# A change to a kernel

A Trainium2 kernel in raw Bass. Each change is traced through the code before it is run; then its result is given, and at the end why.

## The inputs

From the reference program:

~~~python
D_MODEL = 1024
BATCH = 1
SEQ = 256
DEPTH = 2
HEAD_DIM = 64
POOL_WINDOWS = (2, 4, 8, 16)
POOL_GROUPS = 4
POOL_GROUP_DIM = 64
POOL_WIDTH = POOL_GROUPS * POOL_GROUP_DIM
DIFF_HEADS = 4
DIFF_V_DIM = 2 * HEAD_DIM
DIFF_QK_WIDTH = DIFF_HEADS * 2 * HEAD_DIM
DIFF_WIDTH = DIFF_HEADS * DIFF_V_DIM
SB_HEADS = 4
SB_WIDTH = SB_HEADS * HEAD_DIM
FOX_HEADS = 4
FOX_WIDTH = FOX_HEADS * HEAD_DIM
N_BRANCHES = 4
BRANCH_WIDTHS = (POOL_WIDTH, DIFF_WIDTH, SB_WIDTH, FOX_WIDTH)
MIX_WIDTH = POOL_WIDTH + DIFF_WIDTH + SB_WIDTH + FOX_WIDTH
IN_SPLITS = (POOL_WIDTH,
             DIFF_QK_WIDTH, DIFF_QK_WIDTH, DIFF_WIDTH,
             SB_WIDTH, SB_WIDTH, SB_WIDTH,
             FOX_WIDTH, FOX_WIDTH, FOX_WIDTH, FOX_HEADS,
             N_BRANCHES * D_MODEL)
D_IN = sum(IN_SPLITS)
D_FF = -(-(8 * D_MODEL) // (3 * 256)) * 256
Q_BLOCK = 128
ROPE_THETA = 10000.0
NORM_EPS = 1e-6
kernel_name = 'hybrid_gated_parallel_mixers'
_drawn_inputs = setup_inputs
def setup_inputs(seed: int = 0) -> dict:
    key = jax.random.key(seed)
    ks = jax.random.split(key, 22)
    branch_row_scale = jnp.concatenate(
        [jnp.full((w,), w ** -0.5, jnp.float32) for w in BRANCH_WIDTHS])[:, None]
    return {
        'x': _normal(ks[0], (BATCH, SEQ, D_MODEL), 1.0),
        'attn_norm': 1.0 + _normal(ks[1], (DEPTH, D_MODEL), 0.02),
        'ffn_norm': 1.0 + _normal(ks[2], (DEPTH, D_MODEL), 0.02),
        'w_in': _normal(ks[3], (DEPTH, D_MODEL, D_IN), D_MODEL ** -0.5),
        'b_gate': _normal(ks[4], (DEPTH, N_BRANCHES, D_MODEL), 0.1),
        'b_forget': 3.0 + _normal(ks[5], (DEPTH, FOX_HEADS), 0.5),
        'pool_w': _normal(ks[6], (DEPTH, POOL_GROUPS, POOL_GROUP_DIM, POOL_GROUP_DIM), POOL_GROUP_DIM ** -0.5),
        'pool_scale': 1.0 + _normal(ks[7], (DEPTH, POOL_WIDTH), 0.02),
        'diff_q_norm': 1.0 + _normal(ks[8], (DEPTH, HEAD_DIM), 0.02),
        'diff_k_norm': 1.0 + _normal(ks[9], (DEPTH, HEAD_DIM), 0.02),
        'diff_subln': 1.0 + _normal(ks[10], (DEPTH, DIFF_V_DIM), 0.02),
        'lam_q1': _normal(ks[11], (DEPTH, HEAD_DIM), 0.1),
        'lam_k1': _normal(ks[12], (DEPTH, HEAD_DIM), 0.1),
        'lam_q2': _normal(ks[13], (DEPTH, HEAD_DIM), 0.1),
        'lam_k2': _normal(ks[14], (DEPTH, HEAD_DIM), 0.1),
        'fox_q_norm': 1.0 + _normal(ks[15], (DEPTH, HEAD_DIM), 0.02),
        'fox_k_norm': 1.0 + _normal(ks[16], (DEPTH, HEAD_DIM), 0.02),
        'w_branch': _normal(ks[17], (DEPTH, MIX_WIDTH, D_MODEL), 1.0) * branch_row_scale,
        'w_out': _normal(ks[18], (DEPTH, D_MODEL, D_MODEL), D_MODEL ** -0.5),
        'w_ffn_up': _normal(ks[19], (DEPTH, D_MODEL, 2 * D_FF), D_MODEL ** -0.5),
        'w_ffn_down': _normal(ks[20], (DEPTH, D_FF, D_MODEL), D_FF ** -0.5),
    }
def setup_inputs(seed=0):
    import zlib
    import numpy as np
    out = dict(_drawn_inputs(seed))
    spreads = {}
    factors = {'ffn_norm': 3.148,
     'pool_scale': 4.962,
     'diff_q_norm': 5.343,
     'diff_k_norm': 5.142,
     'diff_subln': 5.259,
     'lam_q1': 2.732,
     'lam_q2': 2.81,
     'lam_k2': 2.675,
     'fox_q_norm': 8.0,
     'fox_k_norm': 8.0}
    for name, (base, spread) in spreads.items():
        noise = np.random.default_rng([zlib.crc32(name.encode()), seed]).standard_normal(out[name].shape)
        drawn = base * np.exp(spread * noise) if base else spread * noise
        out[name] = __import__('jax').numpy.asarray(drawn.astype(out[name].dtype))
    for name, factor in factors.items():
        out[name] = (out[name] * factor).astype(out[name].dtype)
    return out
~~~

## The kernel

This version passes the check below. Parts that the changes do not touch are left out, as marked.

~~~python
import math
from contextlib import ExitStack
import numpy as np
import concourse.bass as bass
from concourse import mybir
F32 = mybir.dt.float32
F32R = mybir.dt.float32r
BF16 = mybir.dt.bfloat16
I32 = mybir.dt.int32
ALU = mybir.AluOpType
ACT = mybir.ActivationFunctionType
AX_X = mybir.AxisListType.X
# ... lines 13 to 16 left out
D = 1024
# ... lines 18 to 23 left out
OFF = dict(u=0, dq=256, dk=768, dv=1280, sq=1792, sv=2304, fk=2816, f=3328, gate=3332)
# ... lines 25 to 29 left out
ITEMS = [
    ("dq", "w_in", [(OFF["dq"], 512)], KD),
    ("ss", "w_in", [(OFF["sq"], 512)], KD),
    ("dk", "w_in", [(OFF["dk"], 512)], KD),
    ("svfq", "w_in", [(OFF["sv"], 512)], KD),
    ("fkfv", "w_in", [(OFF["fk"], 512)], KD),
    ("dv", "w_in", [(OFF["dv"], 512)], KD),
# ... lines 37 to 57 left out
        if name == ("out", 0):
            units += [(n, 0), (n, 2), (n + 1, 0), (n + 1, 2), (n, 4), (n, 6), (n + 1, 4), (n + 1, 6)]
            n += 2
        elif name == ("down", 0):
            for k in range(0, KF - 4, 2):
                units += [(n, k), (n + 1, k)]
            units += [(n, KF - 4), (n, KF - 2), (n + 1, KF - 4), (n + 1, KF - 2)]
            n += 2
        else:
            units += [(n, k) for k in item_k(n)[::2]]
            n += 1
    return units
UNITS = plan_units()
U = len(UNITS)
FIRST = {}
for _u, (_n, _k) in enumerate(UNITS):
    FIRST.setdefault(ITEMS[_n][0], _u)
LAST = {ITEMS[_n][0]: _u for _u, (_n, _k) in enumerate(UNITS)}
GROUPS = {FIRST["dq"]: 4, LAST[("out", 1)] - 3: 4, FIRST[("ffg", 0)]: 4, U - 4: 4}
RAW = 6
NPARAM = 8 * HD + 2 * P + 7
RING = 5
WARM = 48
MASKS_AT = 12
AHEAD = 4
assert (OFF["gate"] + 8 * NC, U) == (7428, 144)
G0 = FIRST[("gate", 0)]
B0 = FIRST[("branch", 0, 0)]
O0 = FIRST[("out", 0)]
F0 = FIRST[("ffg", 0)]
JOBS = [("diff", h) for h in range(4)] + [("fox", p) for p in range(2)]
def timetable(*entries):
    table = {}
    for slot, stage, *args in entries:
        table.setdefault(slot, []).append((stage, *args))
    return table
MIXING_PE = [
    (9, "tr_ss"), (14, "sb_scores", 0), (18, "sb_sums", 0), (20, "sb_out", 0), (20, "sb_scores", 1), (23, "sb_sums", 1),
    (25, "sb_out", 1), (25, "scores", "diff", 0), (30, "tr_probs", "diff", 0), (30, "scores", "diff", 1),
    (30, "pv", "diff", 0), (35, "cum"), (35, "scores", "diff", 2), (35, "tr_probs", "diff", 1), (37, "scores", "diff", 3),
    (37, "pv", "diff", 1), (37, "tr_forget"), (39, "tr_probs", "diff", 2), (42, "pv", "diff", 2), (42, "tr_probs", "diff", 3),
    (42, "scores", "fox", 0), (42, "pv", "diff", 3), (47, "tr_probs", "fox", 0), (47, "scores", "fox", 1), (47, "pool_a"),
    (47, "pv", "fox", 0), (50, "pool_b"), (52, "tr_probs", "fox", 1), (56, "pv", "fox", 1), (68, "tr_merged", 0),
    (73, "tr_merged", 1)]
_PE = [(0, "tr_norm", "attn", 0, 1)] + MIXING_PE + [(F0, "tr_norm", "ffn", 0, 1)]
_PE.sort(key=lambda e: e[0])
PE_TIMETABLE = timetable(*_PE)
BIAS_AT = [G0 + 1 + 4 * g for g in range(8)]
PE_MID = {0: [("tr_norm", "attn", 1, 0), ("tr_norm", "attn", 1, 1)],
          F0 - 4: [("tr_norm", "ffn", 0, 0)],
          F0: [("tr_norm", "ffn", 1, 0), ("tr_norm", "ffn", 1, 1)]}
PE_NEXT = ("tr_norm", "attn", 0, 0)
def stage_parts(stage, *args):
    if stage == "tr_norm":
        which, t, b = args
        return [((stage, which, t, b), "ABTO"[2 * t + b])]
    if stage == "tr_ss":
        return [((stage, t), "TO"[t]) for t in range(TT)]
    if stage in ("cum", "pool_a", "pool_b", "tr_forget"):
        return [((stage,), "T")]
    if stage in ("sb_scores", "sb_sums"):
        return [((stage, args[0]), "AB")]
    if stage == "sb_out":
        return [((stage, args[0]), "O")]
    if stage == "scores":
        kind, h = args
        return [((stage, kind, h), "AB")]
    if stage == "tr_probs":
        return [((stage, *args), "T" if args[0] == "diff" else "TO")]
    if stage == "pv":
        return [((stage, *args), "O")]
    if stage == "tr_merged":
        return [((stage, args[0], t), ("AB", "TO")[args[0]][t]) for t in range(TT)]
    raise ValueError(stage)
STAGE_EVENTS = [e for e, _ in stage_parts(*PE_NEXT)]
for _u in range(U):
    for _s in PE_TIMETABLE.get(_u, []) + PE_MID.get(_u, []):
        STAGE_EVENTS += [e for e, _ in stage_parts(*_s)]
QUAD = 32
NQUAD = P // QUAD
# ... lines 138 to 150 stand in the diff
        SPREAD_AT.setdefault(_u + AHEAD + _a, []).append((("act", _p), _a))
# ... lines 152 to 159 stand in the diff
    (42, "softmax", "fox", 0), (46, "sigmoid", 0, 0), (46, "probs_evac", "fox", 0), (48, "softmax", "fox", 1),
    (48, "pool_evac_a"), (48, "sigmoid", 0, 1), (48, "sigmoid", 1, 0), (48, "sigmoid", 1, 1), (48, "pv_evac", "fox", 0),
    (49, "pool_evac_b"), (52, "probs_evac", "fox", 1), (53, "sigmoid", 2, 1), (53, "sigmoid", 2, 0), (55, "diff_evac", 1),
    (55, "diff_evac", 0), (56, "pv_evac", "fox", 1), (60, "sigmoid", 3, 0), (61, "sigmoid", 3, 1), (69, "merged_evac", 0),
# ... lines 164 to 176 stand in the diff
    (71, "merged_evac", 1)]
def evacuations(mixing, *branches):
    norms = [(0, "residual", "down", 1, 1), (0, "gain", "attn", 1, 1),
             (0, "norm_evac", "attn", 0, 0), (0, "norm_evac", "attn", 0, 1), (0, "squares", "attn", 0),
             (1, "norm_evac", "attn", 1, 0), (1, "norm_evac", "attn", 1, 1), (1, "squares", "attn", 1)]
    ffn = [(F0 - 3, "residual", "out", 0, 0), (F0 - 3, "gain", "ffn", 0, 0),
           (F0 - 3, "residual", "out", 0, 1), (F0 - 3, "gain", "ffn", 0, 1),
           (F0 - 1, "residual", "out", 1, 0), (F0 - 1, "gain", "ffn", 1, 0),
           (F0 - 1, "norm_evac", "ffn", 0, 0),
           (F0, "residual", "out", 1, 1), (F0, "gain", "ffn", 1, 1), (F0, "norm_evac", "ffn", 0, 1), (F0, "squares", "ffn", 0),
           (F0 + 1, "norm_evac", "ffn", 1, 0), (F0 + 1, "norm_evac", "ffn", 1, 1), (F0 + 1, "squares", "ffn", 1), (F0 + 2, "norm_ffn")]
    for p in range(NPAIR):
        ffn += [(FIRST[("ffu", p)], "ff_gate", p)]
    ffn += [(FF_DONE[NPAIR], "ff_gate", NPAIR)]
    for p, u in enumerate(FF_DONE):
        ffn += [(u, "ff_up", p), (FF_TURN[p], "act_turn", p), (FF_TURN[p] + 6, "act_evac", p)]
    ffn += [(U - 3, "residual", "down", 0, 0), (U - 3, "gain", "attn", 0, 0),
            (U - 3, "residual", "down", 0, 1), (U - 3, "gain", "attn", 0, 1),
            (U - 1, "residual", "down", 1, 0), (U - 1, "gain", "attn", 1, 0)]
    return sorted(norms + mixing + list(branches) + ffn, key=lambda e: e[0])
BRANCHES = [(LAST[("branch", _j, _n)] + 1, "branch", _j, _n) for _j in range(2) for _n in range(4)]
NORM_AHEAD = ("norm_evac", "attn", 0, 0)
ACT_ORDER = evacuations(MIXING_ACT)
DVE_ORDER = evacuations(MIXING_DVE, *BRANCHES)
ACT_TIMETABLE, DVE_TIMETABLE = timetable(*ACT_ORDER), timetable(*DVE_ORDER)
def evac_events(order):
    out = []
    for _, *s in order:
        if s[0] == "norm_evac":
            out += [("norm", *s[1:])]
        elif s[0] == "pool_evac_b":
            out += [("pool", 0), ("pool", 1)]
        elif s[0] == "sb_evac":
            out += [("sb", s[1])]
        elif s[0] == "pv_evac" and s[1] == "fox":
            out += [("fox", s[2])]
        elif s[0] == "diff_evac":
            out += [("diff", s[1])]
        elif s[0] == "merged_evac":
            out += [("merged", s[1], t) for t in range(TT)]
        elif s[0] == "act_evac":
            out += [("act", s[1], t) for t in range(TT)]
    return out
def constant_blocks():
    q = np.arange(P)
    key, col = q[:, None], q[None, :]
    blocks = {}
    blocks["ident"] = np.eye(P)
    blocks["causal"] = np.where(col > key, NEG, 0.0)
    blocks["strict_neg"] = np.where(key >= col, NEG, 0.0)
    blocks["minus_upto"] = (key <= col) * -1.0
    blocks["minus_from"] = (key >= col) * -1.0
    blocks["minus_ones"] = -np.ones((P, P))
    half = HD // 2
    inv = np.float32(10000.0) ** (-np.arange(half, dtype=np.float32) / np.float32(half))
    ang = np.arange(SEQ, dtype=np.float32)[:, None] * inv[None, :]
    cos, sin = np.cos(ang), np.sin(ang)
    cc = np.concatenate([cos, cos], 1).reshape(TT, P, HD)
    ss = np.concatenate([-sin, sin], 1).reshape(TT, P, HD)
    blocks["cos"] = cc.transpose(1, 0, 2).reshape(P, -1)
    blocks["sin"] = ss.transpose(1, 0, 2).reshape(P, -1)
    lam = [0.8 - 0.6 * math.exp(-0.3 * layer) for layer in range(DEPTH)]
    blocks["lam"] = np.tile(np.array(lam), (P, 1))
    blocks["one_minus_lam"] = np.tile(1.0 - np.array(lam), (P, 1))
    src, dst = np.arange(SEQ)[:, None], np.arange(SEQ)[None, :]
    assert REACH >= P + max(POOL_WINDOWS) - 1
    for g, w in enumerate(POOL_WINDOWS):
        band = ((src <= dst) & (src > dst - w)) / np.minimum(dst + 1, w) - (src == dst)
        blocks[f"band0_{g}"] = band[0:P, 0:REACH]
        blocks[f"band1_{g}"] = band[P:, P:]
    return {n: np.ascontiguousarray(b, dtype=np.float32) for n, b in blocks.items()}
def build(nc, x, attn_norm, ffn_norm, w_in, b_gate, w_branch, w_out, w_ffn_up, w_ffn_down, consts, params, turned_x, out):
    cblocks = constant_blocks()
    ccol, ncol = {}, 0
    for name, block in cblocks.items():
        ccol[name] = (ncol, block.shape[1])
        ncol += block.shape[1]
    first_band = ccol["band0_0"][0]
    weights = {"w_in": w_in, "w_branch": w_branch, "w_out": w_out, "w_up": w_ffn_up, "w_down": w_ffn_down}
    with ExitStack() as ctx:
# ... lines 257 to 277 left out
        x_sb = sb("x_sb", [P, TT, D])
        hT = [sb("hT_hi", [P, KD, SEQ], F32R, align=LINE), sb("hT_lo", [P, KD, SEQ], F32R, align=LINE)]
        wide = sb("wide", [P, TT, 4 * D])
        con = sb("con", [P, ncol])
        masks = sb("masks", [P, 3, P], BF16)
        sums = sb("sums", [P, 2, P], F32R)
        bias = sb("bias", [P, 2, NC])
        parameters = sb("parameters", [P, NPARAM])
        gains = parameters[:, 0:4 * HD].rearrange("p (n d) -> p n d", n=4)
        lamv = parameters[:, 4 * HD:8 * HD].rearrange("p (n d) -> p n d", n=4)
        poolw = parameters[:, 8 * HD:8 * HD + 2 * P].rearrange("p (n d) -> p n d", n=2)
        b_f, psc, subln = (parameters[:, 8 * HD + 2 * P + a:8 * HD + 2 * P + b] for a, b in ((0, 4), (4, 6), (6, 7)))
        ropeA = sb("ropeA", [P, 2, TT, HD])
        ropeB = sb("ropeB", [P, 2, TT, HD])
        small = sb("small", [P, 16])
        gsub, neglam, lam_e, lam_s = small[:, 7:8], small[:, 8:9], small[:, 9:11], small[:, 11:13]
        warm = sb("warm", [P, P], BF16)
        stat = sb("stat", [P, 80])
        eps_heads = sb("eps_heads", [P, TT])
        row_max = sb("row_max", [P, 4])
        inverse = sb("inverse", [P, 4])
        y_norm = {"attn": sb("y_attn", [P, TT]), "ffn": sb("y_ffn", [P, TT])}
        ssq = sb("ssq", [P, TT, 2])
        nmx = sb("nmx", [P, 4])
        den = sb("den", [P, 4])
        fg = sb("fg", [P, 5, 8])
        mixing = ExitStack()
        oT = [sb("oT_hi", [P, 10, SEQ], F32R, mixing, LINE), sb("oT_lo", [P, 10, SEQ], F32R, mixing, LINE)]
        queries = [sb(f"queries_{part}", [P, 4, SEQ], F32R, mixing, LINE) for part in ("hi", "lo")]
        keys = [sb(f"keys_{part}", [P, 4, SEQ], F32R, mixing) for part in ("hi", "lo")]
        qT = {"dq": queries, "dk": keys, "fq": queries, "fk": keys}
        sT = keys
        sticks = ExitStack()
        softplus = [sb(f"softplus_{part}", [P, 2, 384], F32R, sticks) for part in ("hi", "lo")]
        sticks.close()
        v_d = sb("v_d", [P, TT, 512], F32, mixing)
        fox_gained = sb("fox_gained", [P, TT, 512], F32, mixing)
        foxes = {"fq": fox_gained[:, :, 0:256], "fk": fox_gained[:, :, 256:512]}
        o_d = sb("o_d", [P, TT, 4, P], F32, mixing)
        v_s = sb("v_s", [P, TT, 256], F32, mixing)
        v_f = sb("v_f", [P, TT, 256], F32, mixing)
        forget_rows = sb("forget_rows", [P, P + 16], F32, mixing)
        forget_window = {(w, t): forget_rows[:, 8 * i + 4 * t:8 * i + 4 * t + P] for i, w in enumerate(("fq", "fk")) for t in range(TT)}
        forgets = {w: forget_rows[:, 8 * i:8 * i + P].rearrange("p (h r) -> p h r", h=4)[:, :, 0:8]
                   .rearrange("p h (t f) -> p t h f", t=TT) for i, w in enumerate(("fq", "fk"))}
        forgetsT = {"fq": queries[0][:, 2, :], "fk": keys[0][:, 2, :]}
        sb1 = sb("sb1", [P, 2, 384], F32, mixing)
        sb2 = sb("sb2", [P, 2, 384], F32, mixing)
        expd = sb2
        probs_room = sb("probs_room", [P, 1152], F32, mixing)
        probs_diff = probs_room[:, 0:384]
        probs_of = {"diff": [probs_diff[:, :]], "fox": [sb1[:, 0, :], sb1[:, 1, :]]}
        probsT = probs_room[:, 384:1152].rearrange("p (i q) -> p i q", i=2)
        mixing.close()
        ffn_area = ExitStack()
        aT = [sb("aT_hi", [P, KF, SEQ], F32R, ffn_area, LINE), sb("aT_lo", [P, KF, SEQ], F32R, ffn_area, LINE)]
        ffn_area.close()
        def scratch(t, n, width=512):
            return wide[:, t, 2048 + n * 512:2048 + n * 512 + width]
        XN, TA, TB, SQ = range(4)
        def xn(which, t):
            at, width = {"dq": (2048, 512), "dk": (0, 512), "fq": (512, 256), "fk": (768, 256), "fox": (512, 512)}[which]
            return wide[:, t, at:at + width]
        pool_u = [v_s[:, t, :] for t in range(TT)]
        pooledT = foxes["fq"][:, :, :]
        first_gain = wide[:, 0, 0:KD]
        first_x = wide[:, 0, KD:KD + KD * SEQ].rearrange("p (k q) -> p k q", k=KD)
        def hn(t):
            return wide[:, t, 0:D]
        gain_row = {"ffn": wide[:, 0, D:2 * D], "attn": wide[:, 1, D:2 * D]}
        def merged(t):
            return wide[:, t, 0:D]
        def ff_tmp(t, p, width):
            return wide[:, t, 2048 + 1024 * (p % 2):2048 + 1024 * (p % 2) + width]
        def quads(words):
            return words.rearrange("p (g t k q) -> p g t k q", g=NQUAD, t=TT, k=4)
        early = (quads(wide[:, 0, D:2 * D]), quads(wide[:, 1, D:2 * D]))
        late = (quads(v_d[:, :, :].rearrange("p t d -> p (t d)")), quads(o_d[:, :, :, :].rearrange("p t h d -> p (t h d)")))
        normed_place = (quads(wide[:, 0, 0:D]), quads(wide[:, 1, 0:D]))
        unused = (quads(o_d[:, :, :, :].rearrange("p t h d -> p (t h d)")), quads(probs_room[:, 0:D]))
        def turning(stage):
            kind = stage if isinstance(stage, str) else stage[0]
            blocks = FF_BLOCKS[stage[1]] if kind == "act" else 4
            return (*{"act": normed_place, "dq": unused, "dk": unused, "diff": late, "merged": late}.get(kind, early), blocks)
        def spread_columns(stage, t, blocks):
            return turning(stage)[1][:, :, t, blocks[0]:blocks[1], :].rearrange("p g k q -> p k g q")
        def by_quads(part, blocks, t):
            return part[:, blocks[0]:blocks[1], t * P:(t + 1) * P].rearrange("p k (g q) -> p k g q", g=NQUAD)
        def act_blocks(p):
            return 4 * p, 4 * p + FF_BLOCKS[p]
        def ff_act(t, p, width):
            return wide[:, t, 2560 + 1024 * (p % 2):2560 + 1024 * (p % 2) + width]
        def c(name):
            a, w = ccol[name]
            return con[:, a:a + w]
        bulk = ctx.enter_context(nc.psum_tensor("bulk", [P, 2, TT, NC], F32))
        bankAB = ctx.enter_context(nc.psum_tensor("bankAB", [P, 2, NC], F32))
        bankT = ctx.enter_context(nc.psum_tensor("bankT", [P, NC], F32))
        bankO = ctx.enter_context(nc.psum_tensor("bankO", [P, NC], F32))
        bank = {"A": bankAB[:, 0, :], "B": bankAB[:, 1, :], "T": bankT[:, :], "O": bankO[:, :]}
        y_attn, y_ffn = y_norm["attn"], y_norm["ffn"]
        def item_bank(layer, n, t):
            return bulk[:, (layer * NITEM + n) % 2, t, :]
        raw_loaded = [sem(f"raw_loaded{s}") for s in range(RAW)]
        hi_ready = signal("hi_ready", range(U))
        lo_ready = signal("lo_ready", range(U))
        unit_done = signal("unit_done", range(U))
        early_done = signal("early_done", EARLY)
        stage_done = signal("stage_done", STAGE_EVENTS, -2 * TT)
        lhs_hi = signal("lhs_hi", evac_events(ACT_ORDER), KD - 2 - 2 * TT)
        lhs_lo = signal("lhs_lo", evac_events(DVE_ORDER), KD - 2 * TT)
        warm_ready, bands_loaded = sem("warm_ready"), sem("bands_loaded")
        consts_loaded, params_loaded = sem("consts_loaded"), sem("params_loaded")
        x_loaded = [sem(f"x_loaded{t}") for t in range(TT)]
        turned_x_loaded = [sem(f"turned_x_loaded{e}") for e in range(KD // 2)]
        first_x_loaded, first_tile_hi = [sem(f"first_x_loaded{k}") for k in range(2)], sem("first_tile_hi")
        first_tile_loaded = [sem(f"first_tile_loaded{u}") for u in range(2)]
        first_tile_ready = sem("first_tile_ready")
        gain_loaded = {"attn": sem("attn_gain_loaded"), "ffn": sem("ffn_gain_loaded")}
        bias_loaded = [sem("bias_loaded0"), sem("bias_loaded1")]
        stored, last_sum = sem("stored"), sem("last_sum")
        all_but_last_done, last_columns_done = sem("all_but_last_done"), sem("last_columns_done")
        masks_ready, fills_ready = sem("masks_ready"), sem("fills_ready")
        act_step, vec_step, pool_step = sem("act_step"), sem("vec_step"), sem("pool_step")
        squares = signal("squares", [(w, t) for w in ("dq", "dk", "fq", "fk") for t in range(TT)])
        normed = signal("normed", [(w, t) for w in ("dq", "dk", "fox") for t in range(TT)])
        rotated = signal("rotated", [(w, t) for w in ("dq", "dk", "fq", "fk") for t in range(TT)])
        tables_ready = signal("tables_ready", ["rope"])
        u_ready = signal("u_ready", range(TT))
        forget_in = signal("forget_in", range(TT))
        forget_ln = signal("forget_ln", ["ln"])
        forget_out = signal("forget_out", ["softplus", "aug"])
        pooled = signal("pooled", ["pooled"])
        turned = [(w, t) for w in ("dq", "dk") for t in range(TT)] + ["fq", "fk"]
        qkT_ready = signal("qkT_ready", turned)
        forgetsT_ready = signal("forgetsT_ready", ["both"])
        qkT_hi = signal("qkT_hi", turned)
        sT_hi = signal("sT_hi", range(TT))
        ss_staged = signal("ss_staged", range(TT))
        sT_ready = signal("sT_ready", range(TT))
        sb_ln = signal("sb_ln", range(2))
        sb_sp = signal("sb_sp", range(2))
        sb_hi = signal("sb_hi", range(2))
        sb_lo = signal("sb_lo", range(2))
        sb_w = signal("sb_w", range(2))
        v_ready = signal("v_ready", [(v, t) for v in ("sv", "fv", "dv") for t in range(TT)])
        jobs = JOBS
        maxed = signal("maxed", jobs)
        exped = signal("exped", jobs)
        probs_ready = signal("probs_ready", jobs)
        probsT_ready = signal("probsT_ready", jobs)
        o_d_ready = signal("o_d_ready", range(4))
        o_sq = signal("o_sq", ["squares"])
        o_normed = signal("o_normed", ["normed"])
        lam_exp = signal("lam_exp", ["exp"])
        lam_sum = signal("lam_sum", ["sum", "lam"])
        gate_ready = signal("gate_ready", [(g, t) for g in range(8) for t in range(TT)])
        gate_open = signal("gate_open", [(n, t) for n in range(4) for t in range(TT)])
        gated = signal("gated", [(j, n, t) for j in range(2) for n in range(4) for t in range(TT)])
        summed = signal("summed", [(j, n) for j in range(2) for n in (1, 2)])
        merged_ready = signal("merged_ready", [(j, t) for j in range(2) for t in range(TT)])
        x_out = signal("x_out", [(t, j) for t in range(TT) for j in range(2)])
        x_down = signal("x_down", [(t, j) for t in range(TT) for j in range(2)])
        sumsq = {w: signal(f"sumsq_{w}", [(t, j) for t in range(TT) for j in range(2)]) for w in ("attn", "ffn")}
        hn_ready = {w: signal(f"hn_ready_{w}", [(t, j) for t in range(TT) for j in range(2)], -2 * TT if w == "attn" else 0) for w in ("attn", "ffn")}
        y_ready = {w: signal(f"y_ready_{w}", ["y"]) for w in ("attn", "ffn")}
        ff_sig = signal("ff_sig", [(p, t) for p in range(NPAIR + 1) for t in range(TT)])
        ff_gated = signal("ff_gated", [(p, t) for p in range(NPAIR + 1) for t in range(TT)])
        ff_ready = signal("ff_ready", [(p, t) for p in range(NPAIR + 1) for t in range(TT)])
        turned_stages = list(TURN_AT) + [("act", p) for p in range(NPAIR + 1)]
        spread_stages = [s for s in turned_stages if s not in BY_DRAM]
        block_turned = signal("block_turned", turned_stages)
        block_spread = signal("block_spread", spread_stages)
        rows_out = signal("rows_out", BY_DRAM)
# ... lines 452 to 474 left out
        def released_by(name, t):
            return {
                "dq": (normed, ("dq", t)), "pf": (u_ready, t), "dk": (normed, ("dk", t)), "ss": (ss_staged, t),
                "svfq": (squares, ("fq", t)), "fkfv": (squares, ("fk", t)), "dv": (v_ready, ("dv", t)),
# ... lines 479 to 484 left out
        def _(sp):
# ... lines 486 to 508 left out
            tiles = w_in[0, 2 * P:4 * P, OFF["dq"]:OFF["dq"] + NC].rearrange("(k p) n -> k p n", p=P)
# ... lines 510 to 519 left out
            for layer in range(DEPTH):
                for u in range(U):
# ... lines 522 to 541 left out
                    for stage, a in SPREAD_AT.get(u, ()):
                        turned, spread, blocks = turning(stage)
# ... lines 544 to 550 left out
                        for b in range(NQUAD):
                            sp.dma_start(spread[b * QUAD:(b + 1) * QUAD, a, :, 0:blocks, :],
                                         turned[a * QUAD:(a + 1) * QUAD, b, :, 0:blocks, :]).then_inc(block_spread, 16)
# ... lines 554 to 571 left out
        def _(pool):
# ... lines 573 to 585 left out
            for layer in range(DEPTH):
# ... lines 587 to 596 left out
                def rotate(which, t):
                    i = ("dq", "dk").index(which)
# ... lines 599 to 610 left out
                def fox_gain(which, t):
                    i = 2 + ("fq", "fk").index(which)
                    pool.wait_ge(normed, nth(normed, layer, ("fox", t)))
# ... lines 614 to 616 left out
                for which in ("dq", "dk"):
# ... lines 618 to 627 left out
                for j in range(2):
                    for n in range(1, 4):
                        for t in range(TT):
                            pool.wait_ge(gated, nth(gated, layer, (j, n, t)))
                            m = merged(t)[:, j * NC:(j + 1) * NC]
# ... lines 633 to 639 left out
        def _(act):
# ... lines 641 to 683 left out
            def qk_norm(layer, which):
                if which == "dk":
# ... lines 686 to 698 left out
            def qk_evac(layer, which):
# ... lines 700 to 721 left out
            def dv(layer):
                for t in range(TT):
                    wait_item(act, layer, "dv", t)
                    act.activation(v_d[:, t, :], item_bank(layer, ITEM_AT["dv"], t), ACT.Copy, scale=y_attn[:, t:t + 1]) \
# ... lines 726 to 731 left out
            def sb_logs(layer, pair):
# ... lines 733 to 738 left out
            def sb_split(layer, pair):
                act.wait_ge(sb_sp, nth(sb_sp, layer, pair))
                act.activation(softplus[0][:, :, :], sb2[:, :, :], ACT.Copy).then_inc(sb_hi, 1)
            def sb_weights(layer, pair):
                act.wait_ge(stage_done, nth(stage_done, layer, ("sb_sums", pair)))
                act.activation(sb1[:, :, :], bankAB[:, :, 0:384], ACT.Exp).then_inc(sb_w, 1)
            def sb_evac(layer, pair):
                act.wait_ge(stage_done, nth(stage_done, layer, ("sb_out", pair)))
                lhs_part(layer, ("sb", pair), oT[0][:, 6 + pair, :], bank["O"][:, 0:SEQ])
            def svfq(layer):
                act.wait_ge(normed, nth(normed, layer, ("dk", 1)))
                fox_staged(layer, "fq", "svfq", 256, v_s)
            def fkfv(layer):
                fox_staged(layer, "fk", "fkfv", 0, v_f)
            def fox_evac(layer, which):
                wait_spread(act, layer, "fox")
                at = 2 * ("fq", "fk").index(which)
                for t in range(TT):
                    last = act.activation(by_quads(qT[which][0], (0, 2), t), spread_columns("fox", t, (at, at + 2)), ACT.Copy)
# ... lines 758 to 762 left out
            def softmax(layer, kind, h):
# ... lines 764 to 772 left out
            def probs_evac(layer, kind, h):
                act.wait_ge(stage_done, nth(stage_done, layer, ("tr_probs", kind, h)))
                ins = act.activation(probsT[:, 0, :], bank["T"][:, 0:384], ACT.Copy)
                if kind == "fox":
                    ins = act.activation(probsT[:, 1, :], bank["O"][:, 0:384], ACT.Copy)
                ins.then_inc(probsT_ready, 1)
            def pv_evac(layer, kind, h):
                if kind == "fox":
                    act.wait_ge(stage_done, nth(stage_done, layer, ("pv", kind, h)))
                    lhs_part(layer, ("fox", h), oT[0][:, 8 + h, :], bank["O"][:, 0:SEQ])
            def diff_evac(layer, t):
                wait_spread(act, layer, "diff")
                lhs_part(layer, ("diff", t), by_quads(oT[0], (2, 6), t), spread_columns("diff", t, (0, 4)), gsub)
# ... lines 786 to 789 left out
            def merged_evac(layer, j):
                for t in range(TT):
                    act.wait_ge(stage_done, nth(stage_done, layer, ("tr_merged", j, t)))
                    lhs_part(layer, ("merged", j, t), hT[0][:, 4 * j:4 * j + 4, t * P:(t + 1) * P],
# ... lines 794 to 810 left out
            stages = dict(residual=nothing, gain=nothing, squares=row_squares, norm_ffn=nothing, norm_evac=norm_evac,
                          qk_norm=qk_norm, lambda_sums=lambda_sums, lambdas=nothing, pf=pf, sb_split=sb_split, maxima=nothing,
                          sb_mask=nothing, fox_norm=nothing,
                          fox_forget=fox_forget, qk_evac=qk_evac, cum_evac=nothing, pool_evac_a=pool_evac_a,
                          pool_evac_b=pool_evac_b, ss=ss, ss_evac=ss_evac, sb_logs=sb_logs, svfq=svfq,
                          sb_weights=sb_weights, sb_evac=sb_evac, forget_evac=forget_evac, fox_evac=fox_evac, fkfv=fkfv, dv=dv,
                          softmax=softmax, probs_evac=probs_evac, pv_evac=pv_evac, diff_norm=nothing,
                          diff_evac=diff_evac, gate=nothing, sigmoid=sigmoid, branch=nothing,
                          merged_evac=merged_evac, ff_gate=ff_gate, ff_up=nothing, turn=nothing, act_turn=nothing, act_evac=act_evac)
# ... lines 820 to 822 left out
            act.dma_start(raw[:, 0, 0, :], w_in[0, 0:P, OFF["dq"]:OFF["dq"] + NC]).then_inc(first_tile_loaded[0], 16)
            act.dma_start(raw[:, 0, 1, :], w_in[0, P:2 * P, OFF["dq"]:OFF["dq"] + NC]).then_inc(raw_loaded[0], 16)
# ... lines 825 to 838 left out
            for g in range(DEPTH * U):
                layer, u = divmod(g, U)
                for stage, *args in ACT_TIMETABLE.get(u, ()):
# ... lines 842 to 856 left out
        def _(vec):
# ... lines 858 to 922 left out
            def head_sums(layer, which):
                for t in range(TT):
                    vec.wait_ge(squares, nth(squares, layer, ("fk" if which == "fox" else which, t)))
# ... lines 926 to 934 left out
            def head_norm(layer, which):
                heads, n = 8, TT * 8
                if which != "dq":
# ... lines 938 to 943 left out
                rsqrt(n + TT if which == "dq" else n)
                for t in range(TT):
                    src = xn("fox", t) if which == "fox" else item_bank(layer, ITEM_AT[which], t)
# ... lines 947 to 949 left out
                if which == "dq":
                    vec.tensor_copy(y_attn[:, :], y_[:, n:n + TT]).then_inc(y_ready["attn"], 1)
                    vec.wait_ge(y_ready["attn"], nth(y_ready["attn"], layer, "y"))
            def qk_norm(layer, which):
                head_norm(layer, which)
            def fox_norm(layer):
                head_norm(layer, "fox")
# ... lines 957 to 998 left out
            def sb_mask(layer, pair):
# ... lines 1000 to 1002 left out
            def sb_split(layer, pair):
# ... lines 1004 to 1006 left out
            def qk_evac(layer, which):
# ... lines 1008 to 1011 left out
            def fox_evac(layer, which):
                vec.wait_ge(qkT_hi, nth(qkT_hi, layer, which))
                at = 2 * ("fq", "fk").index(which)
                for t in range(TT):
                    high, low = (by_quads(part, (0, 2), t) for part in qT[which])
                    last = vec.tensor_tensor(low, spread_columns("fox", t, (at, at + 2)), high.bitcast(F32), ALU.subtract)
# ... lines 1018 to 1027 left out
            def sb_evac(layer, pair):
                lhs_rest(layer, ("sb", pair), oT[1][:, 6 + pair, :], bank["O"][:, 0:SEQ], oT[0][:, 6 + pair, :])
            def maxima(layer, kind, h):
# ... lines 1031 to 1036 left out
            def softmax(layer, kind, h):
# ... lines 1038 to 1044 left out
                if kind == "diff":
# ... lines 1046 to 1055 left out
                else:
                    for i in range(2):
                        vec.tensor_scalar(probs_of["fox"][i][:, 0:256], expd[:, i, 0:256], r[:, i:i + 1], None, ALU.mult)
                        last = vec.tensor_scalar(probs_of["fox"][i][:, 256:384], expd[:, i, 256:384],
                                                 r[:, 2 + i:3 + i], None, ALU.mult)
                last.then_inc(probs_ready, 1)
            def pv_evac(layer, kind, h):
                if kind == "diff":
# ... lines 1064 to 1066 left out
                else:
                    lhs_rest(layer, ("fox", h), oT[1][:, 8 + h, :], bank["O"][:, 0:SEQ], oT[0][:, 8 + h, :])
# ... lines 1069 to 1081 left out
            def diff_evac(layer, t):
                vec.wait_ge(lhs_hi, nth(lhs_hi, layer, ("diff", t)))
                src = spread_columns("diff", t, (0, 4))
# ... lines 1085 to 1106 left out
            def merged_evac(layer, j):
                for t in range(TT):
                    lhs_rest(layer, ("merged", j, t), hT[1][:, 4 * j:4 * j + 4, t * P:(t + 1) * P],
# ... lines 1110 to 1126 left out
            def turn_blocks(layer, stage, ready, event, source):
                vec.wait_ge(ready, nth(ready, layer, event))
                turned, _, blocks = turning(stage)
                for t in range(TT):
                    last = vec.transpose(turned[:, :, t, 0:blocks, :].rearrange("p g k q -> p k g q"),
                                         source(t).rearrange("p (k g q) -> p k g q", g=NQUAD, q=QUAD))
                last.then_inc(block_turned, 1)
            def turn(layer, stage):
                if stage == "dq":
                    turn_blocks(layer, stage, *(rotated, ("dq", 1)), lambda t: xn("dq", t))
                elif stage == "dk":
                    turn_blocks(layer, stage, *(rotated, ("dk", 1)), lambda t: xn("dk", t))
                elif stage == "fox":
                    turn_blocks(layer, stage, *(rotated, ("fk", 1)), lambda t: fox_gained[:, t, :])
                elif stage == "diff":
# ... lines 1142 to 1150 left out
            stages = dict(qk_sums=qk_sums, row_mean=row_mean, residual=residual, gain=gain, squares=nothing, norm_ffn=norm_ffn, norm_evac=norm_evac,
                          qk_norm=qk_norm, lambda_sums=lambda_sums, lambdas=lambdas, pf=pf_items, sb_split=sb_split, maxima=maxima,
                          fox_forget=fox_forget, qk_evac=qk_evac, cum_evac=cum_evac, pool_evac_a=nothing,
                          pool_evac_b=pool_evac_b, ss=nothing, ss_evac=ss_evac, sb_logs=nothing, svfq=nothing,
                          sb_mask=sb_mask, fox_norm=fox_norm,
                          sb_weights=nothing, sb_evac=sb_evac, forget_evac=nothing, fox_evac=fox_evac, fkfv=nothing, dv=nothing,
                          softmax=softmax, probs_evac=nothing, pv_evac=pv_evac, diff_norm=diff_norm,
                          diff_evac=diff_evac, gate=gate, sigmoid=nothing, branch=branch,
                          merged_evac=merged_evac, ff_gate=ff_gate, ff_up=ff_up, turn=turn, act_turn=act_turn, act_evac=act_evac)
# ... lines 1160 to 1176 left out
            for g in range(DEPTH * U):
                layer, u = divmod(g, U)
                if g == FIRST["dk"]:
# ... lines 1180 to 1186 left out
                for stage, *args in DVE_TIMETABLE.get(u, ()):
# ... lines 1188 to 1205 left out
        def _(pe):
# ... lines 1207 to 1308 left out
            def scores(layer, kind, h):
                pe.wait_ge(masks_ready, 1)
                q, k = ("dq", "dk") if kind == "diff" else ("fq", "fk")
                for event in (("dq", 1), ("dk", 1)) if kind == "diff" else ("fq", "fk"):
                    pe.wait_ge(qkT_ready, nth(qkT_ready, layer, event))
                if kind == "fox":
# ... lines 1315 to 1321 left out
                if kind == "fox":
# ... lines 1323 to 1335 left out
            def tr_probs(layer, kind, h):
                pe.wait_ge(probs_ready, nth(probs_ready, layer, (kind, h)))
                banks = "T" if kind == "diff" else "TO"
# ... lines 1339 to 1343 left out
            def pv(layer, kind, h):
                pe.wait_ge(probsT_ready, nth(probsT_ready, layer, (kind, h)))
                if kind == "diff":
                    pe.wait_ge(v_ready, nth(v_ready, layer, ("dv", 1)))
# ... lines 1348 to 1353 left out
                else:
                    pe.wait_ge(v_ready, nth(v_ready, layer, ("fv", 1)))
                    take("O", lhs_lo, layer, ("fox", h))
# ... lines 1357 to 1363 left out
            def tr_merged(layer, j):
                for t in range(TT):
                    pe.wait_ge(merged_ready, nth(merged_ready, layer, (j, t)))
                    name = ("AB", "TO")[j][t]
                    take(name, lhs_lo, layer, ("merged", j, t))
                    for k in range(4):
                        ins = pe.transpose(bank[name][:, k * P:(k + 1) * P], merged(t)[:, (4 * j + k) * P:(4 * j + k + 1) * P], identity)
# ... lines 1371 to 1374 left out
            def lhs_of(name, k, t):
                kind = name if isinstance(name, str) else name[0]
                if kind == "branch":
                    event = (("pool", k) if k < 2 else ("diff", t) if k < 6 else ("sb", k - 6) if k < 8 else ("fox", k - 8))
# ... lines 1379 to 1381 left out
                if kind == "out":
                    return hT, ("merged", k // 4, t)
# ... lines 1384 to 1468 left out
            for layer in range(DEPTH):
                u = 0 if layer else GROUPS[0]
                while u < U:
                    if layer == 0 and u == FIRST["dk"]:
                        pe.wait_ge(consts_loaded, 16)
                    for stage, *args in PE_TIMETABLE.get(u, ()):
                        stages[stage](layer, *args)
                    size = GROUPS.get(u, 1)
# ... lines 1477 to 1479 left out
                    else:
# ... lines 1481 to 1484 left out
                        for stage, *args in PE_MID.get(u, ()):
# ... lines 1486 to 1547 left out
~~~

## The check

Each version is built for the chip and then run in the instruction-level simulator with its race detector on. The run must end, and the outputs must be finite and agree with the reference within bounds. A version can fail by a data race, a semaphore race, a deadlock, NaN or inf, wrong values, a read of memory that it has not written, or a refusal by the build. The simulator fills memory that was never written with NaN and refuses most reads of bytes that still belong to an earlier tile.

## Change 1, to the kernel above

~~~diff
--- before.py
+++ after.py
@@ -138,13 +138,13 @@
 FF_BLOCKS = [4] * NPAIR + [2]
 FF_DONE = [FIRST[("ffu", _p)] + 4 for _p in range(NPAIR)] + [LAST["fflast"] + 1]
 FF_TURN = [_u + 1 for _u in FF_DONE[:-1]] + [FF_DONE[-1] + 4]
-TURN_AT = {"dq": 13, "dk": 19, "fox": 33, "diff": 48}
+TURN_AT = {"dq": 14, "dk": 19, "fox": 33, "diff": 48}
 SPREAD_AT = {}
 BY_DRAM = ('dq', 'dk', 'fox', 'diff')
-for _s in ('dk', 'fox', 'diff'):
+for _s in ('fox', 'diff'):
     for _a, _way in enumerate(("out", "back")):
         SPREAD_AT.setdefault(TURN_AT[_s] + AHEAD + _a, []).append((_s, _way))
-for _s in ('dq',):
+for _s in ('dq', 'dk'):
     SPREAD_AT.setdefault(TURN_AT[_s] + AHEAD, []).extend([(_s, "out"), (_s, "back")])
 for _p, _u in enumerate(FF_TURN):
     for _a in range(NQUAD):
@@ -152,8 +152,8 @@
 EARLY = [name for g, size in GROUPS.items() for name, last in LAST.items() if g <= last < g + size]
 MIXING_ACT = [
     (4, "qk_norm", "dq"), (8, "ss"), (10, "ss_evac"), (11, "lambda_sums"), (14, "qk_norm", "dk"), (14, "sb_logs", 0),
-    (14, "sb_split", 0), (16, "sb_weights", 0), (19, "svfq"), (19, "qk_evac", "dq"), (20, "sb_logs", 1), (21, "sb_split", 1),
-    (21, "sb_evac", 0), (21, "fkfv"), (22, "sb_weights", 1), (24, "qk_evac", "dk"), (25, "sb_evac", 1), (25, "dv"),
+    (14, "sb_split", 0), (16, "sb_weights", 0), (19, "svfq"), (20, "sb_logs", 1), (21, "sb_split", 1), (21, "sb_evac", 0),
+    (21, "fkfv"), (22, "sb_weights", 1), (22, "qk_evac", "dq"), (24, "qk_evac", "dk"), (25, "sb_evac", 1), (25, "dv"),
     (27, "softmax", "diff", 0), (29, "probs_evac", "diff", 0), (30, "pf"), (30, "fox_forget"), (32, "softmax", "diff", 1),
     (36, "softmax", "diff", 2), (37, "probs_evac", "diff", 1), (37, "forget_evac"), (38, "softmax", "diff", 3),
     (38, "probs_evac", "diff", 2), (39, "fox_evac", "fq"), (39, "fox_evac", "fk"), (41, "probs_evac", "diff", 3),
@@ -164,13 +164,13 @@
     (72, "merged_evac", 1)]
 MIXING_DVE = [
     (3, "qk_sums", "dq"), (5, "row_mean"), (5, "qk_norm", "dq"), (7, "lambda_sums"), (7, "ss_evac"), (10, "lambdas"),
-    (13, "turn", "dq"), (14, "qk_norm", "dk"), (14, "sb_mask", 0), (14, "sb_split", 0), (19, "qk_evac", "dq"),
-    (19, "turn", "dk"), (20, "sb_mask", 1), (20, "sb_split", 1), (22, "sb_evac", 0), (24, "qk_evac", "dk"), (25, "sb_evac", 1),
+    (14, "qk_norm", "dk"), (14, "turn", "dq"), (14, "sb_mask", 0), (14, "sb_split", 0), (19, "turn", "dk"), (20, "sb_mask", 1),
+    (20, "sb_split", 1), (22, "sb_evac", 0), (22, "qk_evac", "dq"), (24, "qk_evac", "dk"), (25, "sb_evac", 1),
     (25, "maxima", "diff", 0), (27, "softmax", "diff", 0), (29, "pf"), (29, "fox_norm"), (29, "fox_forget"),
     (30, "maxima", "diff", 1), (30, "pv_evac", "diff", 0), (32, "softmax", "diff", 1), (32, "gate", 0), (32, "cum_evac"),
     (33, "maxima", "diff", 2), (33, "turn", "fox"), (36, "gate", 1), (37, "softmax", "diff", 2), (37, "maxima", "diff", 3),
     (37, "pv_evac", "diff", 1), (39, "softmax", "diff", 3), (39, "fox_evac", "fq"), (39, "fox_evac", "fk"), (40, "gate", 2),
-    (41, "maxima", "fox", 0), (41, "softmax", "fox", 0), (42, "pv_evac", "diff", 2), (42, "pv_evac", "diff", 3),
+    (41, "pv_evac", "diff", 2), (41, "maxima", "fox", 0), (41, "softmax", "fox", 0), (42, "pv_evac", "diff", 3),
     (44, "gate", 3), (47, "maxima", "fox", 1), (48, "diff_norm"), (48, "pv_evac", "fox", 0), (48, "turn", "diff"),
     (49, "softmax", "fox", 1), (49, "gate", 4), (49, "pool_evac_b"), (52, "gate", 5), (55, "diff_evac", 1),
     (55, "diff_evac", 0), (56, "gate", 6), (57, "pv_evac", "fox", 1), (60, "gate", 7), (69, "merged_evac", 0),
~~~

### Trace

1. The diff, hunk by hunk.
 - `TURN_AT["dq"]` goes from 13 to 14, so dq's SP entries go from slot 17 to slot 14+4 = 18.
 - `dk` joins the loop that puts "out" and "back" in one slot. Both are now at 19+4 = 23; "back" was at 24.
 - `MIXING_ACT`: `qk_evac dq` goes from 19 to 22, behind `sb_weights 1`. It touches queries, `qkT_hi` and dq's spread buffer.
 - `MIXING_DVE`: `turn dq` goes from 13 to 14, behind `qk_norm dk`. `qk_evac dq` goes from 19 (before `turn dk`) to 22 (after it). `pv_evac diff 2` goes from 42 to 41, ahead of `maxima fox 0`.

2. Event numbering. `signal("block_turned", turned_stages)` lists dq, dk, fox, diff, and DVE still turns in that order. `rows_out` follows `BY_DRAM`, and SP's slots 18, 23, 37/38, 52/53 keep that order. `qkT_ready` and `qkT_hi` still see dq before dk, since slots 22 and 24 keep it on both engines. `evac_events` emits nothing for `qk_evac` or for a diff `pv_evac`, so the `lhs_hi` and `lhs_lo` counts stay. No count shifts.

3. `turn dq` behind `qk_norm dk`. Could DVE wait for something that needs dq turned? The item dk is units 8 to 11. Its norm needs `squares` for dk, from ACT's `qk_norm dk` at 14, and that needs the bank after unit 11. Nothing there needs dq's turn. On ACT, `qk_evac dq` is now behind the stick-breaking stages of slots 20 to 22; on PE the first consumer of dq is `scores diff 0` at 25, behind `sb_out 1`. The order agrees, so no cycle arises.

4. `pv_evac diff 2` at 41. PE's slot 42 runs `pv diff 2`, `tr_probs diff 3`, `scores fox 0`, `pv diff 3`. DVE's slot 41 already held `maxima fox 0`, whose scores come after `pv diff 2` in PE order. The earlier evacuation therefore asks PE for less progress than slot 41 already needed. `o_d_ready` still goes 0, 1, 2, 3. This place is sound.

5. Buffers of the dq and dk turns. `turning` has `"dq": unused, "dk": unused`, and `unused = (quads(o_d...), quads(probs_room[:, 0:D]))`. Each view is 4*2*4*32 = 1024 words per partition, with 4 blocks used, so dq and dk share all of both places. o_d is what the turn writes; probs_room[:, 0:1024] is the spread form that the evacuation reads.

6. The old order over these places. On DVE, `(19, "qk_evac", "dq")` came before `(19, "turn", "dk")`. The pattern in the printed `fox_evac` is that ACT waits for the spread and copies to the high part, then DVE waits on `qkT_hi` and subtracts from the same `spread_columns`. Once DVE had passed `qk_evac dq`, both reads of dq's probs_room were behind it. Then `turn dk` ended with `last.then_inc(block_turned, 1)`, SP's "out" came after that, and "back" came after "out". So program order on DVE carried the write-after-read protection of the shared spread place.

7. First question: with `turn dk` ahead of `qk_evac dq`, can it overwrite o_d while dq's "out" DMA reads it? `turn_blocks` prints only `vec.wait_ge(ready, ...)`, here `(rotated, ("dk", 1))`. SP does both dq ways in slot 18, however, and a "back" from DRAM has to follow its own "out". Later weight loads are issued after that. DVE's splits run ahead of its stages: `maxima diff 2` at slot 33 needs PE's slot 35, hence unit 34. By slot 19 DVE should have split unit 20. Provided SP waits for `rows_out` there (lines 544 to 550 are left out), this reuse appears ordered.

8. Second question: does anything hold dk's "back" into probs_room until ACT and DVE have read dq from it? Trip for layer 0:
 - DVE slot 14: `turn dq` writes o_d and increments `block_turned` to 1.
 - SP slot 18: dq goes out to DRAM and back into probs_room.
 - DVE slot 19: `turn dk` writes o_d and increments `block_turned` to 2, needing only `rotated` for dk.
 - SP slot 23: dk goes out, and in the same slot back into probs_room[:, 0:1024].
 - ACT and DVE slot 22: `qk_evac dq` reads probs_room.
 SP's slot 23 runs about four slots ahead of the compute engines, which is what `AHEAD = 4` states, so it pairs with DVE's slot 19 and not 22.

9. Other edges that could close it. SP's weight loads use `RAW = 6` slots, so load 29, issued in SP's slot 23, needs only that unit 23's raw words were consumed. That does not reach either engine's stage of slot 22. `rotated` for dk comes from `normed` for dk, made at DVE slot 14, before dq is evacuated. The `rows_out` count shows dk's rows landed in DRAM; it says nothing about readers of probs_room. The Trainium skill's DMA page says that the ordering a kernel author has is the completion semaphore, so issue order on SP gives dq's readers no protection.

10. Could an unprinted wait on `qkT_ready` for dq stand in SP's lines 544 to 550? They are left out. Such a wait at slot 23 would make SP stand until DVE's slot 22. The old order needed no such wait.

11. Later trips. Layer 1 repeats the same order, with the same exposure. The fox and diff turns use `early` and `late`, and their entries stay where they were. Merging dk's two ways into one slot only brings its "back" forward, which widens the overlap.

12. Weighing. Counts, step 3 and the moved `pv_evac` close. What remains is dk's return DMA into probs_room, unordered with the ACT and DVE reads of dq's spread columns there, since the edge through DVE's order is gone. The race detector should report it before the wrong queries reach an output. A hang is the lesser possibility, if an unseen wait stands in SP. The forecast is a data race on probs_room.

Verdict before the run: it fails with a data race (chance of passing: 14 in 100).

### Result

The version failed with a data race.

~~~text
RaceCondition: Single-core race (core 0)
WRITE(o_d) without proper synchronization with prior op READ(o_d) that updates rows_out to 16, but this WRITE only waited on rows_out >= 0. The prior op is SDMA packets on HWDGE queue of SP (qSPDynamicHW) engines 0,1,2,3,4,5,6,7,8,9,10,11,12,13,14,15 (#36 on engine 0).
Prior Instruction I-109 :  SP DMACopy wait:S[block_turned]>=1 out=[dt.float32@rows_dq_set:[[1024, 128], [1, 1024]]] in=[dt.float32@o_d_set:[[1024, 128], [1, 1024]]] queue=qSPDynamicHW mode=Copy oob_is_err=True cce_op=AluOpType.bypass single_packet=False ant_dge_precooked=True  update:S[rows_out]+=16
Current Instruction I-2716 : DVE StreamTranspose wait:S[rotated]>=4 out=[dt.float32@o_d_set:[[1024, 128], [32, 4], [256, 4], [1, 32]]] in=[dt.float32@wide_set:[[8192, 128], [1, 512]]] 
~~~

## Trying a fix

Steps 7 and 8 name the two reuses. Step 7 judged the o_d one ordered; the message refutes that: DVE I-2716, `turn dk`, waits only on `rotated` >= 4, with `rows_out` >= 0, against SP I-109's o_d read. Step 8's probs_room reuse is open too. Placing `turn dk` behind `qk_evac dq` closes both.

~~~diff
--- before.py
+++ after.py
@@ -139,5 +139,5 @@
 FF_DONE = [FIRST[("ffu", _p)] + 4 for _p in range(NPAIR)] + [LAST["fflast"] + 1]
 FF_TURN = [_u + 1 for _u in FF_DONE[:-1]] + [FF_DONE[-1] + 4]
-TURN_AT = {"dq": 14, "dk": 19, "fox": 33, "diff": 48}
+TURN_AT = {"dq": 14, "dk": 22, "fox": 33, "diff": 48}
 SPREAD_AT = {}
 BY_DRAM = ('dq', 'dk', 'fox', 'diff')
@@ -165,6 +165,6 @@
 MIXING_DVE = [
     (3, "qk_sums", "dq"), (5, "row_mean"), (5, "qk_norm", "dq"), (7, "lambda_sums"), (7, "ss_evac"), (10, "lambdas"),
-    (14, "qk_norm", "dk"), (14, "turn", "dq"), (14, "sb_mask", 0), (14, "sb_split", 0), (19, "turn", "dk"), (20, "sb_mask", 1),
-    (20, "sb_split", 1), (22, "sb_evac", 0), (22, "qk_evac", "dq"), (24, "qk_evac", "dk"), (25, "sb_evac", 1),
+    (14, "qk_norm", "dk"), (14, "turn", "dq"), (14, "sb_mask", 0), (14, "sb_split", 0), (20, "sb_mask", 1),
+    (20, "sb_split", 1), (22, "sb_evac", 0), (22, "qk_evac", "dq"), (22, "turn", "dk"), (24, "qk_evac", "dk"), (25, "sb_evac", 1),
     (25, "maxima", "diff", 0), (27, "softmax", "diff", 0), (29, "pf"), (29, "fox_norm"), (29, "fox_forget"),
     (30, "maxima", "diff", 1), (30, "pv_evac", "diff", 0), (32, "softmax", "diff", 1), (32, "gate", 0), (32, "cum_evac"),
~~~

`qk_evac dq` should follow dq's return DMA and ACT's read, so `turn dk` behind it orders both o_d and probs_room. SP's dk entries move to slot 26, keeping the distance of `AHEAD`. The new risk is a hang: `qk_evac dk` at 24 needs slot 26 of SP, but with `RAW = 6` load 32, issued there, needs only unit 26 consumed, which DVE splits in its slot 22. Event order stays dq, dk, fox, diff. A pass is likely. Chance of passing: 85 in 100.

The patched version passed the check.

The pass confirms that `turn dk` behind `qk_evac dq` satisfies the detector for `o_d`; it does not show the `probs_room` overlap by itself, since no run reported it. The patched version was not run on a chip. The order cures the reuse. It gives up the early dk turn: slot 22 instead of 19, with SP's dk entries at 26 instead of 23. That `qk_evac dq` follows the return DMA rests on left-out lines, and so does the argument that load 32 needs only unit 26 consumed.

## Why change 1 failed

An engine may rewrite a place that an SP DMA reads only when its waits, direct or through a chain, show that the DMA has completed. The rule comes from the message and the code, and the Trainium skill's DMA page agrees that the completion semaphore is the ordering an author has. Before the change, DVE's `(19, "qk_evac", "dq")` ahead of `(19, "turn", "dk")` gave that order, going by the printed `fox_evac` pattern. A chip would be exposed too: corrupted dq rows are possible there, not certain (not run).

The trace in hindsight. Steps 5 and 6 decided it: dq and dk share `unused`, and the evacuation that separated them moved behind `turn dk`. Step 7 is false in "this reuse appears ordered": the run reported that reuse. It rested on left-out SP lines and a guess about weight loads. Step 12 is false in "What remains is dk's return DMA into probs_room": the `o_d` reuse remained too, and it is the one that the run reported, where the step forecast `probs_room`. The `probs_room` overlap of step 8 is likely real but no run reported it; the patched version restores the order for both places. Step 12's possible hang did not come first. The counts recompute: slots 18 and 23, 1024 words, units 8 to 11.

To carry over. When an evacuation moves past a later stage's turn, check every place the two stages share. At the DMA's source, the next write needs an order behind the earlier DMA's read; at its destination, the next write needs an order behind the engines that read the earlier data. An argument through unprinted weight-load waits does not close it.
